# A change to a kernel

A Trainium2 kernel in raw Bass. Each change is traced through the code before it is run; then its result is given, and at the end why.

## The inputs

From the reference program:

~~~python
D_MODEL = 1024
BATCH = 1
SEQ = 512
DEPTH = 1
HEAD_DIM = 64
MIX_WIDTH = D_MODEL
A_WIDTH = D_MODEL // 4
A_HEADS = A_WIDTH // HEAD_DIM
A_DK = HEAD_DIM
A_DV = HEAD_DIM
B_WIDTH = D_MODEL // 2
B_BLOCKS = B_WIDTH // HEAD_DIM
B_CONV = 4
LRU_C = 8.0
C_WIDTH = MIX_WIDTH - A_WIDTH - B_WIDTH
C_HEADS = C_WIDTH // HEAD_DIM
C_DV = HEAD_DIM
C_DK = C_DV // 2
C_GATE_RANK = 16
C_GATE_NORM = 16.0
CHUNK = 64
D_FF = 2688
FFN_CONV = 3
EPS = 1e-6
F_FLOOR = 1e-20
IN_SIZES = (A_HEADS * A_DK, A_HEADS * A_DK, A_HEADS * A_DV, A_HEADS * A_DV,
            B_WIDTH, B_WIDTH,
            C_HEADS * C_DK, C_HEADS * C_DK, C_WIDTH, C_WIDTH, C_GATE_RANK)
IN_SPLITS = tuple(int(s) for s in np.cumsum(IN_SIZES)[:-1])
IN_COLS = int(sum(IN_SIZES))
DEPTH_2 = 2
Q_BLOCK = 128
N_MIXERS = 2
DIFF_HEADS = 8
DIFF_HEAD_DIM = D_MODEL // (2 * DIFF_HEADS)
SB_HEADS = 16
SB_HEAD_DIM = D_MODEL // SB_HEADS
N_GROUPS = 4
EXPERTS_PER_GROUP = 8
N_EXPERTS = N_GROUPS * EXPERTS_PER_GROUP
def setup_inputs(seed=0):
    out = dict(first_inputs(seed))
    for name, value in second_inputs(seed + 1).items():
        if name != "x":
            out[name + "_2"] = value
    return out
def setup_inputs(seed=0):
    import zlib
    import numpy as np
    out = dict(_drawn_inputs(seed))
    spreads = {}
    factors = {'rg_b_a': 4.77,
     'rg_b_x': 3.14,
     'gla_b_gate': 3.288,
     'gla_norm': 2.746,
     'norm1_g_2': 4.777,
     'norm2_g_2': 3.682,
     'diff_lambda_q2_2': 4.326,
     'diff_lambda_k2_2': 8.0,
     'diff_subln_g_2': 6.368,
     'router_group_b_2': 6.657,
     'router_expert_b_2': 7.187,
     'final_norm_g_2': 2.954}
    for name, (base, spread) in spreads.items():
        noise = np.random.default_rng([zlib.crc32(name.encode()), seed]).standard_normal(out[name].shape)
        drawn = base * np.exp(spread * noise) if base else spread * noise
        out[name] = jnp.asarray(drawn.astype(out[name].dtype))
    for name, factor in factors.items():
        out[name] = (out[name] * factor).astype(out[name].dtype)
    return out
~~~

## The kernel

This version passes the check below. Parts that the changes do not touch are left out, as marked.

~~~python
from contextlib import ExitStack, contextmanager
import concourse.bass as bass
from concourse import mybir
ALU = mybir.AluOpType
ACT = mybir.ActivationFunctionType
AX_X = mybir.AxisListType.X
F32 = mybir.dt.float32
I32 = mybir.dt.int32
U8 = mybir.dt.uint8
P = 128
T = 512
TT = T // P
# ... lines 13 to 18 left out
A_TILES, B_TILES = A_W // P, B_W // P
C_DK = 32
B_TAPS, FFN_TAPS = 4, 3
RANK = 16
D_FF = 2688
FT = D_FF // P
# ... lines 25 to 28 left out
DIFF_HEADS, SB_HEADS = 8, 16
# ... lines 30 to 36 left out
EXTRA = 2 * T // BLOCK
# ... lines 38 to 40 left out
RING = 6
# ... lines 42 to 64 left out
class Stream:
    def __init__(self, kit, landed):
        self.kit, self.landed, self.pieces, self.count, self.at = kit, landed, [], [0] * RING, []
# ... lines 68 to 78 left out
    def load(self, sp, n):
        if n >= RING:
            before = self.pieces[n - RING]
            sp.wait_ge(self.kit.used[before.group][before.used], before.used_at)
        for dst, src in self.pieces[n].loads:
            sp.dma_start(dst, src).then_inc(self.landed[n % RING], 16)
# ... lines 85 to 95 left out
    for tt in (0, 1):
# ... lines 97 to 101 left out
    for tt in (1, 3):
# ... lines 103 to 108 left out
    for tt in (2, 3):
# ... lines 110 to 117 left out
    for tt in (0, 2):
# ... lines 119 to 123 left out
def norm_tensor(pe, k, s):
    for tt in range(TT):
        s.after(pe, "xn_act" if tt % 2 else "xn_dve", tt // 2 + 1)
        for c in range(KD):
            mm = pe.transpose(k.ps[:, c, tt * P:(tt + 1) * P], k.xn[:, tt, c::KD], k.ident[:, :])
# ... lines 129 to 135 left out
    for tt in range(TT):
# ... lines 137 to 146 left out
    for tt in range(TT):
# ... lines 148 to 151 left out
        mm = pe.matmul(out, w[:, c, cols], x[:, c, :], start=(c == 0), stop=(c == chunks - 1))
    return mm
def tokens(pe, out, x, tt, w, chunks=KD):
    for c in range(chunks):
        mm = pe.matmul(out, x[:, c, tt * P:(tt + 1) * P], w[:, c, :], start=(c == 0), stop=(c == chunks - 1))
# ... lines 157 to 173 left out
def unit_of(t, kind, i=0, pair=0):
    base = 10 * t
    if kind == "turn":
        return base
    if kind == "state":
        return base + 1
    return base + 2 + (i if t < 2 else 2 * i + pair)
# ... lines 181 to 205 left out
def first_block_tensor(pe, k):
# ... lines 207 to 239 left out
    def unit(t, kind, i, pair):
# ... lines 241 to 247 left out
        if kind == "turn":
            pe.wait_ge(s.prep_ready, PREPS * t + 1)
            for c in range(TT - 1):
                mm = pe.transpose(a[:, c * P:(c + 1) * P], k.kd[:, c * P:(c + 1) * P], k.ident[:, :])
# ... lines 252 to 269 left out
    def out_pair(tile, pair):
# ... lines 271 to 277 left out
        for c in range(TT):
# ... lines 279 to 281 left out
            if c:
                pe.matmul(out, k.q0[:, t % 2, c * P:(c + 1) * P], k.st(t, c - 1)[:, pair * P:(pair + 1) * P],
                          start=True, stop=False, skip_group_check=True)
            for n in range(2):
                v = tile.v[:, c, (head + n) * HEAD:(head + n + 1) * HEAD]
                mm = pe.matmul(out[:, n * HEAD:(n + 1) * HEAD], k.scores(t, 2 * pair + n)[:, c * P:(c + 1) * P], v,
                               start=(c == 0), stop=True, skip_group_check=True)
        mm.then_inc(s.out_done, 1)
    def turn_outputs(ready, emptied, at):
        pe.wait_ge(ready, 1)
        for f in range(2):
            for tt in range(TT):
                mm = pe.transpose(k.ps[:, 2 + f, tt * P:(tt + 1) * P], k.onorm[:, tt, f * P:(f + 1) * P], k.ident[:, :])
            mm.then_inc(s.out_turned, 1)
    def modulate(j):
# ... lines 297 to 304 left out
        for c in range(KD):
            g = c % 4
            mm = pe.matmul(main_bank(k, j)[32 * g:32 * g + 32, :], k.cond[:, c, :], k.w(n)[:, c, :],
                           start=(c < 4), stop=(c >= 4), skip_group_check=True)
# ... lines 309 to 353 left out
        for tt in range(TT):
            bank = 4 * half + tt
            tokens(pe, k.ps[:, bank, :], k.oT, tt, k.w(n)).then_inc(s.w_out_done, 1)
def first_block_scalar(act, k):
# ... lines 358 to 407 left out
    def prep(t, kind, i):
        tile = k.tiles[t]
        if kind == "q0":
# ... lines 411 to 413 left out
            act.activation(k.q0[:, t % 2, :], tile.cum, ACT.Exp).then_inc(s.exp_ready, 1)
# ... lines 415 to 417 left out
        arg = k.arg[:, n % 2, :]
        act.activation(arg, arg, ACT.Exp).then_inc(s.exp_ready, 1)
# ... lines 420 to 427 left out
    act.activation(k.sp_e[:, :], k.cols_of("rg_lambda"), ACT.Abs).then_inc(s.par_act, 1)
    act.wait_ge(s.par_act, 1)
    act.activation(k.sp_e[:, :], k.sp_e[:, :], ACT.Exp, scale=-1.0).then_inc(s.par_act, 1)
    act.wait_ge(s.lb_arg, 1)
    act.activation(k.lb_e[:, :], k.lb_e[:, :], ACT.Exp).then_inc(s.par_act, 1)
# ... lines 433 to 453 left out
    act.activation(k.f2c, k.lfC, ACT.Abs).then_inc(s.par_act, 1)
    act.wait_ge(s.par_act, 5)
    act.activation(k.f2c, k.f2c, ACT.Exp, scale=-1.0).then_inc(s.par_act, 1)
# ... lines 457 to 465 left out
    for j in range(LATE_JOB, JOBS_1):
# ... lines 467 to 470 left out
        if 0 <= t < B_TILES and step == 0:
# ... lines 472 to 476 left out
            act.activation(k.ga[:, t, :], k.ga[:, t, :], ACT.Exp, scale=k.sp8n[:, t:t + 1]).then_inc(s.B_a, 1)
# ... lines 478 to 484 left out
def first_block_vector(dve, k, ch):
# ... lines 486 to 489 left out
    dve.tensor_tensor(k.lb_e[:, :], lb, lb, ALU.subtract).then_inc(s.lb_arg, 1)
# ... lines 491 to 493 left out
    ch.link(dve.tensor_tensor(k.lb[:, :], k.lb_e[:, :], k.lb_e[:, :], ALU.subtract))
# ... lines 495 to 508 left out
        ins = dve.tensor_scalar(f, f, 2.0 ** -60, None, ALU.max)
# ... lines 510 to 516 left out
    def cumulate(t):
        cum = k.tiles[t].cum
        for c in range(TT):
            part = cum[:, c * P:(c + 1) * P]
            ins = dve.tensor_tensor_scan(part, k.ones[:, :], part, 0.0, ALU.mult, ALU.add)
        ins.then_inc(s.cum_ready, 1)
        dve.wait_ge(s.cum_ready, t + 1)
    def prep(t, kind, i):
# ... lines 525 to 528 left out
        if kind == "kd":
            if t:
                dve.wait_ge(s.unit_done, unit_of(t - 1, "turn") + 1)
            ins = dve.tensor_tensor(k.kd[:, :], tile.key, k.arg[:, n % 2, :], ALU.mult)
# ... lines 533 to 535 left out
        else:
# ... lines 537 to 542 left out
            e = k.arg[:, n % 2, :].rearrange("p (s h l) -> p s h l", **seg)
# ... lines 544 to 548 left out
    def empty(t, kind, i=0, pair=0):
# ... lines 550 to 559 left out
        elif kind == "state":
            for c in range(TT - 1):
                m = ch.mark(dve.memset(k.st(t, c), 0.0))
            ch.after(m)
            for c in range(TT - 1):
                for h in range(tile.heads):
# ... lines 566 to 569 left out
                    if c == 0:
                        m = dve.tensor_copy(k.st(t, 0)[r, own], src)
                    else:
                        m = dve.scalar_tensor_tensor(out=k.st(t, c)[r, own], in0=k.st(t, c - 1)[r, own], scalar=k.eL[r, c:c + 1],
# ... lines 574 to 637 left out
    for t in range(B_TILES):
# ... lines 639 to 641 left out
        ch.link(dve.tensor_scalar(out, k.xb[:, t, 3:3 + T], k.col("rg_w", 3 * B_TILES + t), k.col("rg_b", t), ALU.mult, ALU.add))
        for tap in range(B_TAPS - 1):
            ins = dve.scalar_tensor_tensor(out=out, in0=k.xb[:, t, tap:tap + T], scalar=k.col("rg_w", tap * B_TILES + t),
# ... lines 645 to 658 left out
        for tt in range(TT):
# ... lines 660 to 663 left out
def first_block_gpsimd(pool, k):
# ... lines 665 to 667 left out
    def prep(t, kind, i):
# ... lines 669 to 673 left out
        arg = k.arg[:, n % 2, :]
        if kind == "kd":
            pool.wait_ge(s.cum_ready, t + 1)
            c = tile.cum.rearrange("p (c i) -> p c i", c=TT)
            ins = pool.tensor_tensor(arg.rearrange("p (c i) -> p c i", c=TT), c[:, :, P - 1:P].to_broadcast([P, TT, P]), c, ALU.subtract)
        else:
            half = LEVELS[i]
            c = tile.cum.rearrange("p (s h l) -> p s h l", h=2, l=half)
            out = arg.rearrange("p (s h l) -> p s h l", h=2, l=half)
            mid = c[:, :, 0, half - 1:half].to_broadcast([P, T // (2 * half), half])
            pool.tensor_tensor(out[:, :, 0, :], mid, c[:, :, 0, :], ALU.subtract)
            ins = pool.tensor_tensor(out[:, :, 1, :], c[:, :, 1, :], mid, ALU.subtract)
# ... lines 686 to 690 left out
    def softplus():
# ... lines 692 to 705 left out
    softplus()
# ... lines 707 to 775 left out
def ffn_vector(dve, k, ch):
# ... lines 777 to 779 left out
    for c in range(FFN_PIECES):
        for g in gate_tiles(c):
# ... lines 782 to 785 left out
            ch.link(dve.tensor_scalar(out, src[:, 2:2 + T], k.col("ffn_w", 2 * FT + g), k.col("ffn_b", g), ALU.mult, ALU.add))
            ch.link(dve.scalar_tensor_tensor(out=out, in0=src[:, 0:T], scalar=k.col("ffn_w", g), in1=out,
                                             op0=ALU.mult, op1=ALU.add))
            dve.scalar_tensor_tensor(out=out, in0=src[:, 1:1 + T], scalar=k.col("ffn_w", FT + g), in1=out,
# ... lines 790 to 795 left out
        for tt in range(TT):
# ... lines 797 to 833 left out
        for tt in range(TT):
# ... lines 835 to 838 left out
        for tt in range(TT):
# ... lines 840 to 846 left out
def diff_tensor(pe, k, a):
# ... lines 848 to 856 left out
    def turn(i):
# ... lines 858 to 860 left out
        for kt in range(i % TT + 1):
            cols = slice(kt * P, (kt + 1) * P)
            mm = pe.transpose(k.ps[:, 4 + i % 2, cols], k.sm[:, i % 2, 0, cols], k.ident[:, :])
        mm.then_inc(a.turned, 1)
    def values(i):
# ... lines 866 to 869 left out
        for kt in range(qt + 1):
            mm = pe.matmul(k.ps[:, 6 + h % 2, qt * P:(qt + 1) * P], k.aT[:, i % 2, kt * P:(kt + 1) * P],
                           k.v[:, kt, h * P:(h + 1) * P], start=(kt == 0), stop=(kt == qt))
        mm.then_inc(a.valued, 1)
    def turn_head(h):
        pe.wait_ge(a.head_normed, h + 1)
        for tt in range(TT):
            mm = pe.transpose(k.ps[:, 6 + h % 2, tt * P:(tt + 1) * P], k.hd[:, tt * P:(tt + 1) * P], k.ident[:, :])
# ... lines 878 to 890 left out
def diff_scalar(act, k, a):
    for i in range(DIFF_UNITS + 5):
        if i < DIFF_UNITS:
            kw = (i % TT + 1) * P
            act.wait_ge(a.maxed, i + 1)
            for m in range(2):
                buf = k.sm[:, i % 2, m, 0:kw]
                act.activation(buf, buf, ACT.Exp, bias=k.nmax[:, i % 2, m:m + 1], scale=1.0,
                               accum_out=k.esum[:, i % 2, m:m + 1]).then_inc(a.exped, 1)
        if 1 <= i <= DIFF_UNITS:
# ... lines 901 to 903 left out
            if u >= 2:
                act.wait_ge(a.valued, u - 1)
            act.copy(k.aT[:, u % 2, 0:kw], k.ps[:, 4 + u % 2, 0:kw]).then_inc(a.turned_out, 1)
        if i >= 6 and (i - 6) % TT == 0 and (i - 6) // TT < DIFF_HEADS:
            h = (i - 6) // TT
            act.wait_ge(a.valued, TT * h + TT)
# ... lines 910 to 918 left out
def diff_vector(dve, k, a, ch):
# ... lines 920 to 933 left out
    def back(i):
        kw = (i % TT + 1) * P
        dve.wait_ge(a.exped, 2 * i + 2)
# ... lines 937 to 942 left out
                                 op0=ALU.mult, op1=ALU.add).then_inc(a.weighed, 1)
    def head_norm(h):
        sm = k.hsmall
        dve.wait_ge(a.squared, h + 1)
        hd = k.hd[:, :].rearrange("p (t d) -> p t d", t=TT)
        ch.link(dve.tensor_reduce(sm[:, 0, :], hd, AX_X, ALU.add))
        dve.tensor_scalar(sm[:, 1, :], sm[:, 0, :], 1.0 / P, SUBLN_EPS, ALU.mult, ALU.add).then_inc(a.var, 1)
        dve.wait_ge(a.rooted, h + 1)
        ch.link(dve.reciprocal(sm[:, 3, :], sm[:, 2, :]))
        dve.tensor_tensor(hd, k.ps[:, 6 + h % 2, :].rearrange("p (t d) -> p t d", t=TT),
                          sm[:, 3, :].unsqueeze(2).to_broadcast([P, TT, P]), ALU.mult).then_inc(a.head_normed, 1)
    dve.wait_ge(k.s.dist_ready, 1)
    for i in range(DIFF_UNITS + 3):
        if i < DIFF_UNITS:
            front(i)
        if 1 <= i <= DIFF_UNITS:
            back(i - 1)
        if i >= 6 and (i - 6) % TT == 0:
            head_norm((i - 6) // TT)
SB_AT = (0, 512, 1024, 896)
SB_W = 1280
# ... lines 964 to 988 stand in the diff
        if h % 2 == 0 and h >= 4:
            pe.wait_ge(a.oT_out, h // 2 - 1)
        out = k.ps[h % 2 * HEAD:(h % 2 + 1) * HEAD, 6 + h // 2 % 2, :]
        for kt in range(TT):
            mm = pe.matmul(out[:, kt * P:T], k.v[:, kt, h * HEAD:(h + 1) * HEAD], k.tt[:, h % 2, sb_cols(kt)],
                           start=(kt == 0), stop=(kt == TT - 1))
        mm.then_inc(a.valued, 1)
    pe.wait_ge(a.proj_act, QKV_JOBS // 2)
    pe.wait_ge(a.proj_dve, QKV_JOBS // 2)
    for h in range(SB_HEADS + 2):
        if h < SB_HEADS:
            scores(h)
        if 1 <= h <= SB_HEADS:
            sums(h - 1)
        if h >= 2:
# ... lines 1004 to 1048 stand in the diff
            ins.then_inc(a.sp_masked, 1)
        if h:
# ... lines 1051 to 1057 stand in the diff
    pe.wait_ge(m.router_landed, 64)
    for tt in range(TT):
        for c in range(KD):
            mm = pe.matmul(k.ps[:, 0, tt * 36:(tt + 1) * 36], k.hT[:, c, tt * P:(tt + 1) * P], k.rw[:, c, :],
                           start=(c == 0), stop=(c == KD - 1))
    mm.then_inc(m.logits, 1)
    pe.wait_ge(m.chosen, 1)
    for tt in range(TT):
        for src in range(tt + 1):
            lhs = k.before if src == tt else k.ones
            pe.matmul(k.ps[:, 1, tt * E:(tt + 1) * E], lhs[:, :], k.sel[:, src, :], start=(src == 0), stop=(src == tt))
    for src in range(TT):
        mm = pe.matmul(k.ps[:, 2, 0:E], k.ones[:, :], k.sel[:, src, :], start=(src == 0), stop=(src == TT - 1))
    mm.then_inc(m.ranked, 1)
def router_vector(dve, k, m, ch):
    f = k.route
    def first_of(out, values, top, order, n, scratch):
        ch.link(dve.tensor_tensor(scratch, values, top.to_broadcast([P, TT, n]), ALU.is_equal))
        ch.link(dve.tensor_tensor(scratch, scratch, order.unsqueeze(1).to_broadcast([P, TT, n]), ALU.mult))
        ch.link(dve.tensor_reduce(f("top_order")[:, :, 0], scratch, AX_X, ALU.max))
        ch.link(dve.tensor_tensor(out, scratch, f("top_order").to_broadcast([P, TT, n]), ALU.is_equal))
    dve.wait_ge(m.logits, 1)
    lg = f("logits")
# ... lines 1081 to 1085 left out
    dve.tensor_tensor(f("g_exp"), g, gm.to_broadcast([P, TT, GROUPS]), ALU.subtract).then_inc(m.g_diff, 1)
    first_of(f("g_hot"), g, gm, k.iota[:, 0:GROUPS], GROUPS, f("g_tmp"))
    hot = f("g_hot")
    ch.link(dve.tensor_scalar(f("g_tmp"), hot, -1.0, 1e30, ALU.add, ALU.mult))
    em = f("e_mask")
    for tt in range(TT):
# ... lines 1092 to 1103 left out
    dve.tensor_tensor(f("e2")[:, :, 0], v2[:, :, 0], v1[:, :, 0], ALU.subtract).then_inc(m.e_diff, 1)
# ... lines 1105 to 1112 left out
    ch.link(dve.tensor_tensor(f("cmp"), f("count").unsqueeze(2).to_broadcast([P, E, 8]),
                              k.iota[:, 36:44].unsqueeze(1).to_broadcast([P, E, 8]), ALU.is_gt))
    ch.link(dve.tensor_reduce(f("blocks"), f("cmp"), AX_X, ALU.add))
    ch.link(dve.tensor_tensor_scan(f("end"), k.ones[:, 0:E], f("blocks"), 0.0, ALU.mult, ALU.add))
    ch.mark(dve.tensor_scalar(f("first"), k.iota[:, 68:68 + E], float(BLOCK), None, ALU.mult))
    ch.link(dve.tensor_tensor(f("start"), f("end"), f("blocks"), ALU.subtract))
    ch.link(dve.tensor_scalar(f("start"), f("start"), float(BLOCK), float(BLOCK * (E - 1)), ALU.mult, ALU.add))
    ch.link(dve.tensor_tensor(f("start"), f("start"), f("first"), ALU.subtract))
    rank = k.ps[:, 1, 0:TT * E].rearrange("p (t e) -> p t e", t=TT)
    slot, past = f("e_mask"), f("past")
    for tt in range(TT):
        n = ch.mark(dve.scalar_tensor_tensor(out=past[:, tt, :], in0=rank[:, tt, :], scalar=float(BLOCK), in1=f("start"),
                                             op0=ALU.is_ge, op1=ALU.mult))
# ... lines 1126 to 1142 left out
def router_scalar(act, k, m):
    act.wait_ge(m.g_diff, 1)
    act.activation(k.route("g_exp"), k.route("g_exp"), ACT.Exp).then_inc(m.exps, 1)
    act.wait_ge(m.e_diff, 1)
    act.activation(k.route("e2"), k.route("e2"), ACT.Exp).then_inc(m.exps, 1)
# ... lines 1148 to 1150 left out
def moe_sync(sp, k, m, a):
    kinds = ((m.w_gate, m.gate_landed, m.gated), (m.w_up, m.up_landed, m.upped), (m.w_down, m.down_landed, m.downed))
    def weights(kind, b, expert):
        src = kinds[kind][0][bass.ds(expert, 1), :, :].rearrange("a (p k) n -> p (a k n)", p=P)
        sp.dma_start(k.ring[:, 2 * kind + b, :], src).then_inc(kinds[kind][1], 16)
    late = {(a.first_piece + 6 + half) % RING: half for half in range(2)}
    sp.wait_ge(a.proj, QKV_JOBS)
    for slot in sorted(range(RING), key=lambda n: n in late):
        if slot in late:
            sp.wait_ge(a.out, TT * (late[slot] + 1))
        weights(slot // 2, slot % 2, slot % 2)
    n = pair_count(sp, k, m)
    sp.wait_ge(m.scattered, 16 * 2 * TT)
    sp.dma_start(k.xg[:, :], k.x_slots[0:P, :]).then_inc(m.x_landed, 16)
    with sp.Fori(0, n - 1) as i:
        sp.wait_ge(m.x_turned, i + 2)
        sp.dma_start(k.xg[:, :], k.x_slots[bass.ds(i * P + P, P), :]).then_inc(m.x_landed, 16)
        experts = [sp.value_load(k.meta[0:1, bass.ds(i * 2 + 3 + b, 1)], min_val=0, max_val=E - 1) for b in range(2)]
        for kind in range(3):
            sp.wait_ge(kinds[kind][2], i + 2)
# ... lines 1171 to 1173 left out
def moe_tensor(pe, k, m):
# ... lines 1175 to 1178 left out
    with pe.Fori(0, n) as i:
        pe.wait_ge(m.x_landed, i * 16 + 16)
        for c in range(KD):
            mm = pe.transpose(k.ps[:, c // 4, c % 4 * P:(c % 4 + 1) * P], k.xg[:, c::KD], k.ident[:, :])
# ... lines 1183 to 1195 left out
        for c in range(KH):
            mm = pe.transpose(k.ps[:, 4, c * P:(c + 1) * P], k.hid[:, c::KH], k.ident[:, :])
# ... lines 1198 to 1255 left out
    for tt in range(TT):
# ... lines 1257 to 1261 left out
    for tt in range(TT):
# ... lines 1263 to 1267 left out
    for tt in range(TT):
# ... lines 1269 to 1274 left out
PARAM_ROWS = [("ffn_w", FFN_TAPS * FT), ("ffn_b", FT), ("rg_w", B_TAPS * B_TILES), ("rg_b", B_TILES), ("rg_b_a", B_TILES),
              ("rg_b_x", B_TILES), ("rg_lambda", B_TILES), ("lower", A_TILES), ("gla_b", 1), ("subln", 1)]
PARAM_AT = {name: sum(n for _, n in PARAM_ROWS[:i]) for i, (name, _) in enumerate(PARAM_ROWS)}
PARAMS = sum(n for _, n in PARAM_ROWS)
ROUTE = [("logits", 36), ("g_max", 1), ("g_exp", 4), ("g_hot", 4), ("g_tmp", 4), ("top_order", 1), ("e_mask", 32),
         ("e_tmp", 32), ("v1", 1), ("v2", 1), ("hot1", 32), ("hot2", 32), ("past", 32), ("e2", 1), ("g_sum", 1), ("w1", 1), ("w2", 1)]
def make_constants(pool, k, ch):
    s = k.s
    pool.memset(k.ones[:, :], 1.0)
    ch.link(pool.memset(k.ident[:, :], 0.0))
    pool.affine_select(out=k.ident[:, :], in_=k.ident[:, :], compare_op=ALU.not_equal, fill=1.0, base=0,
                       pattern=[[-1, P]], channel_multiplier=1).then_inc(s.ident_ready, 1)
    pool.wait_ge(s.ident_ready, 1)
    pool.affine_select(out=k.before[:, :], in_=k.ones[:, :], compare_op=ALU.is_gt, fill=0.0, base=0,
                       pattern=[[1, P]], channel_multiplier=-1)
    pool.memset(k.xb[:, :, 0:B_TAPS - 1], 0.0).then_inc(s.pads_ready, 1)
    ch.link(pool.memset(k.mask_f[:, :, :], 0.0))
    for i, half in enumerate(LEVELS):
# ... lines 1293 to 1295 left out
        ch.link(pool.affine_select(out=m, in_=m, compare_op=ALU.is_ge, fill=0.0, base=0,
                                   pattern=[[-2 * half, n], [0, half]], channel_multiplier=1))
        ch.link(pool.affine_select(out=m, in_=m, compare_op=ALU.is_ge, fill=0.0, base=half - 1,
                                   pattern=[[2 * half, n], [0, half]], channel_multiplier=-1))
    ch.link(pool.tensor_copy(k.mask_f[:, N_LEVELS - 1, :], k.ident[:, :]))
    pool.tensor_copy(k.masks[:, :, :], k.mask_f[:, :, :]).then_inc(s.masks_ready, 1)
    it = k.iota_i
    for c0, cn, step, base in ((0, GROUPS, -1, GROUPS), (4, E, -1, E), (36, 8, BLOCK, BLOCK), (44, PAIRS, 2, 0), (68, MAX_BLOCKS, 1, 0)):
        ins = pool.iota(it[:, c0:c0 + cn], pattern=[[step, cn]], base=base, channel_multiplier=0)
# ... lines 1305 to 1308 left out
def parameters_vector(dve, k):
    s = k.s
    dve.wait_ge(s.ident_ready, 1)
    dve.tensor_reduce(k.four[:, :], k.ident[:, 0:P:32], AX_X, ALU.add).then_inc(s.four_ready, 1)
    dve.wait_ge(s.rows_turned, 1)
    dve.tensor_copy(k.cols[:, :], k.ps[:, 0, 0:PARAMS]).then_inc(s.cols_ready, 1)
    dve.wait_ge(s.lam_landed, 64)
    dve.tensor_tensor(k.lprod[:, :], k.lvec[:, 0:4:2], k.lvec[:, 1:4:2], ALU.mult).then_inc(s.lam_prod, 1)
    dve.wait_ge(s.lam_exp, 1)
    dve.tensor_tensor(k.lam_neg[:, :], k.lexp[:, 1:2], k.lexp[:, 0:1], ALU.subtract).then_inc(s.lam_diff, 1)
# ... lines 1319 to 1322 left out
def parameters_tensor(pe, k):
    s = k.s
    pe.wait_ge(s.ident_ready, 1)
    pe.wait_ge(s.rows_landed, 16 * len(PARAM_ROWS))
    pe.transpose(k.ps[:, 0, 0:PARAMS], k.rows[0:PARAMS, :], k.ident[0:PARAMS, 0:PARAMS]).then_inc(s.rows_turned, 1)
    pe.wait_ge(s.lam_prod, 1)
    pe.matmul(k.ps[:, 1, 0:2], k.ones[0:HEAD, :], k.lprod[:, :], start=True, stop=True).then_inc(s.lam_sum, 1)
    pe.wait_ge(s.cols_ready, 1)
    pe.wait_ge(s.lam_exp, 1)
def modulation_gpsimd(pool, k):
# ... lines 1333 to 1343 left out
            pool.tensor_scalar(k.mod[:, l, i, :], k.mod[:, l, i, :], 1.0, None, ALU.add).then_inc(s.mod_steps, 1)
    pool.wait_ge(s.mod_steps, 5)
    pool.wait_ge(s.gains_landed, 16 * 6)
    for l in range(2):
        for i, g in ((1, 2 + 2 * l), (3, 3 + 2 * l)):
            ins = pool.tensor_tensor(k.mod[:, l, i, :], k.mod[:, l, i, :], k.gains[:, g, :], ALU.mult)
    ins.then_inc(s.mod_ready, 1)
def distances_gpsimd(pool, k):
    steps = k.s.dist_steps
    pool.iota(k.dist_i, pattern=[[1, T]], base=-(T - P), channel_multiplier=-1).then_inc(steps, 1)
    pool.wait_ge(steps, 1)
    pool.tensor_copy(k.dist, k.dist_i).then_inc(steps, 1)
    pool.wait_ge(steps, 2)
    pool.tensor_scalar(k.sm[:, 0, 0, :], k.dist, -2.0, 0.0, ALU.mult, ALU.max).then_inc(steps, 1)
    pool.wait_ge(steps, 3)
    pool.tensor_tensor(k.dist, k.dist, k.sm[:, 0, 0, :], ALU.add).then_inc(steps, 1)
    pool.wait_ge(steps, 4)
    pool.memset(k.dist[0:CHUNK, T - CHUNK:T], F_SLOPE_MASK).then_inc(steps, 1)
    pool.wait_ge(steps, 5)
def gate_rows(pool, k, l, v, out, tmp, landed, ready):
    pool.dma_start(out, k.mod_rows[l, v:v + 1, :].to_broadcast([P, D])).then_inc(landed, 16)
    pool.dma_start(tmp, k.ada_b[l:l + 1, v * D:(v + 1) * D].to_broadcast([P, D])).then_inc(landed, 16)
    pool.wait_ge(landed, 32)
    pool.tensor_tensor(out, out, tmp, ALU.add).then_inc(ready, 1)
ARENA = 18124
F_SLOPE_MASK = 1e32
def place(k, nc, ctx):
    def sb(name, shape, dt=F32):
        return ctx.enter_context(nc.sbuf_tensor(name, shape, dt))
    k.ring = sb("ring", [P, RING, SLOT_F])
    xbuf = sb("x", [P, TT * D])
    k.x = xbuf[:, :].rearrange("p (t d) -> p t d", t=TT)
    k.hT = sb("hT", [P, KD, T])
    k.oT = k.hT
    arena = sb("arena", [P, ARENA])
    k.ps = ctx.enter_context(nc.psum_tensor("ps", [P, 8, 512], F32))
    def at(off, *shape, base=arena):
        n = 1
        for d in shape:
            n *= d
        flat = base[:, off:off + n]
        if len(shape) == 2:
            return flat.rearrange("p (a b) -> p a b", b=shape[1])
        if len(shape) == 3:
            return flat.rearrange("p (a b c) -> p a b c", b=shape[1], c=shape[2])
        return flat
    k.ident, k.ones, k.before = sb("ident", [P, P]), sb("ones", [P, P]), sb("before", [P, P])
    k.masks = sb("masks", [P, N_LEVELS, P], U8)
    k.cols = sb("cols", [P, PARAMS])
    k.col = lambda name, i: k.cols[:, PARAM_AT[name] + i:PARAM_AT[name] + i + 1]
    k.cols_of = lambda name: k.cols[:, PARAM_AT[name]:PARAM_AT[name] + dict(PARAM_ROWS)[name]]
# ... lines 1395 to 1397 left out
    k.one_col = k.ones[:, 0:1]
# ... lines 1399 to 1411 left out
    k.arg, k.qk = at(0, 2, T, base=xbuf), at(1024, 2, T, base=xbuf)
    k.kd, k.q0, k.kdT = at(2048, T, base=xbuf), at(2560, 2, T, base=xbuf), at(3584, 3, P, base=xbuf)
    k.f2 = k.qk
    k.qA, k.S_late, k.keyA, k.lfA, k.VA = at(0, 2, T), at(0, 2, T), at(1024, 2, T), at(2048, 2, T), at(3072, TT, 512)
    k.bd = at(1024, 8, P).rearrange("p (g t) c -> p g t c", g=2)
    k.ga = at(3072, B_TILES, T)
    k.qC, k.kC, k.lfC, k.VC = at(5120, T), at(5632, T), at(6144, T), at(6656, TT, 512)
    k.xb, k.xc, k.gg = at(8704, B_TILES, T + B_TAPS - 1), at(10764, B_TILES, T), at(12812, B_TILES, T)
    k.S = at(14860, 2, T)
    k.onorm, k.th, k.part = at(15884, TT, 256), at(15884, 2, T), at(16908, T)
    k.f2c = k.th[:, 0, :]
    k.lr = k.lfC[0:RANK, :]
    k.row = at(17420, 512)[0:1, :]
    k.st = lambda t, c: at(3584 + c * P, P, base=xbuf) if t < 2 else at((3584, 3840, 2048)[c], 2 * P, base=xbuf)
    k.rows, k.mask_f = at(17420, P), at(12812, N_LEVELS, P)
    k.iota_i = at(14860, 68 + MAX_BLOCKS).bitcast(I32)
    k.scores = lambda t, h: k.S[:, h % 2, :] if t < 2 or h < 2 else k.S_late[:, h - 2, :]
    k.tiles = [Tile(k, t) for t in range(3)]
    k.actT, k.gpad, k.conv, k.gelu = at(0, FT, T), at(10752, 2, T + FFN_TAPS - 1), at(11780, 2, T), at(12804, 4, T)
    k.gain_1, k.zero = at(14852, D), at(15876, 512)
    k.q, k.k, k.v = at(0, KD, T), at(4096, KD, T), at(8192, TT, D)
    k.dist, k.sm, k.aT, k.hd = at(12288, T), at(12800, 2, 2, T), at(14848, 2, T), at(15872, T)
# ... lines 1434 to 1440 stand in the diff
                                            at(11776, D))
    route_at, off = {}, 12800
    for name, n in ROUTE:
        route_at[name] = at(off, TT, n)
        off += TT * n
    for name, n in (("count", E), ("blocks", E), ("end", E), ("start", E), ("first", E), ("owner", EXTRA), ("slot_f", TT)):
        route_at[name] = at(off, n)
        off += n
    route_at["cmp"] = at(off, E, 8)
    off += E * 8
    k.sel = at(off, TT, E)
    off += TT * E
    k.route = lambda name: route_at[name]
    k.rw = at(off, KD, 36)
    off += KD * 36
    k.rb = at(off, 36)
    off += 36
    k.gate_m, k.gate_m_b = at(off, D), at(off + D, D)
    off += 2 * D
    assert off + D <= ARENA, off
    k.gain_2 = at(off, D)
    k.yg = at(0, 2 * TT, D)
def semaphores(nc, prefix, names):
    return [nc.alloc_semaphore(name=prefix + n) for n in names.split()]
@contextmanager
def part(nc):
    before = nc.snapshot_sems()
    yield
    nc.all_engine_barrier()
    nc.clear_and_free_semaphores(nc.allocated_since(before))
# ... lines 1471 to 1475 left out
def piece(st, src, c0, n, at=0, width=512, chunks=KD):
    view = st.view(len(st.pieces), chunks, width)
    return view[:, :, at:at + n], src[:, :, c0:c0 + n]
def plan_first_block(k, w):
    s, st = "first", k.stream1
    k.w = st.view
    w_in = rows_strided(w["w_in"][0])
    k.w_in_piece, k.ada_piece = {}, {}
    for j in job_order():
        n = len(st.pieces)
        if j in (0, 4, 8, 12):
            st.add([piece(st, w_in, 128 * j, 512)], s, "main_done", job_count(j + 3))
            k.w_in_piece.update({j + i: n for i in range(4)})
        elif j == 16:
            st.add([piece(st, w_in, 2048, 256, 0, 272), piece(st, w_in, 2816, RANK, 256, 272)], s, "main_done", job_count(18))
            k.w_in_piece.update({j + i: n for i in range(3)})
        elif j == 19:
            st.add([piece(st, w_in, 2304, 512)], s, "main_done", job_count(22))
            k.w_in_piece.update({j + i: n for i in range(4)})
        elif j >= ADA_JOB and j % 2 == ADA_JOB % 2:
            a = (j - ADA_JOB) // 2
            l, c = divmod(a, ADA_PIECES // 2)
            st.add([piece(st, rows_strided(w["ada_w"][l]), c * 512, 512)], s, "main_done", job_count(j))
            k.ada_piece[a] = n
    k.w_out_piece = len(st.pieces)
    for half in range(2):
        st.add([piece(st, rows_tiled(w["w_out"][0]), half * 512, 512)], s, "w_out_done", TT * (half + 1))
    k.ffn_piece = len(st.pieces)
    for c in range(FFN_PIECES):
        tiles = gate_tiles(c)
        n = len(tiles) * P
        for name, used in (("ffn_w_gate", "ffn_gate"), ("ffn_w_val", "ffn_val")):
            st.add([piece(st, rows_strided(w[name][0]), c * 512, n, 0, n)], s, used, tiles[-1] + 1)
    k.down_piece = len(st.pieces)
    down = rows_tiled(w["ffn_w_down"][0])
    for half in range(2):
        for r, (c0, n) in enumerate(DOWN_CHUNKS):
            used = ("down_done", TT * (half + 1)) if r == len(DOWN_CHUNKS) - 1 else ("down_piece_used", 2 * half + r + 1)
            st.add([piece(st, down[:, c0:c0 + n, :], half * 512, 512, chunks=n)], s, *used)
def plan_attention(st, a, w_in, w_out):
    for n in range(6):
        st.add([piece(st, rows_strided(w_in), n * 512, 512)], a, "proj", 4 * (n + 1))
    for half in range(2):
        st.add([piece(st, rows_tiled(w_out), half * 512, 512)], a, "out", TT * (half + 1))
def first_block(nc, k, w):
    s = k.s = Kit()
    (s.S_clear, s.four_ready, s.ident_ready, s.pads_ready, s.masks_ready, s.iota_ready, s.pool_chain, s.dve_chain,
     s.rows_landed, s.rows_turned, s.cols_ready, s.lam_landed, s.lam_prod, s.lam_sum, s.lam_exp, s.lam_diff,
     s.lam_ready, s.gains_landed, s.cond_landed, s.small_landed, s.x_landed, s.main_done, s.main_emptied,
# ... lines 1525 to 1529 left out
     s.down_done, s.x2_ready, s.zero_ready, s.slots_clear, s.mod_landed, s.mod_steps, s.mod_ready, s.gain_landed) = semaphores(
        nc, "", """S_clear four_ready ident_ready pads_ready masks_ready iota_ready pool_chain dve_chain rows_landed
        rows_turned cols_ready lam_landed lam_prod lam_sum lam_exp lam_diff lam_ready gains_landed
        cond_landed small_landed x_landed main_done main_emptied unit_done unit_emptied out_done out_turned
        par_act par_pool sp_recip lb_arg cond_ready f_ready ln_ready cum_ready arg_ready exp_ready
        prep_ready A_normed A_emptied C_normed C_emptied gw_ready bd_clear bd_landed conv_ready gelu_ready
        B_tanh B_a B_square B_sqrt B_sqrt_used B_scan oT_pool row_out w_out_done x_again x1_ready ffn_pads
        ffn_gate ffn_gate_out ffn_val ffn_val_out ffn_conv ffn_gelu down_piece_used down_done x2_ready
        zero_ready slots_clear mod_landed mod_steps mod_ready gain_landed""")
    k.used["first"] = {"main_done": s.main_done, "w_out_done": s.w_out_done, "ffn_gate": s.ffn_gate, "ffn_val": s.ffn_val,
                       "down_piece_used": s.down_piece_used, "down_done": s.down_done}
    s.osq, s.ovar, s.oroot = ([nc.alloc_semaphore(name=f"{n}{i}") for i in range(2)] for n in ("osq", "ovar", "oroot"))
    k.norms, (last,) = norm_group(nc, k, "first_", 2, 1)
    for i, n in enumerate(k.norms):
        n.gain, n.shift = (lambda c, i=i: k.gains[:, i, c:c + 1]), (lambda c: 0.0)
    def x_landed(eng):
        eng.wait_ge(s.x_landed, 16)
    def x1(eng):
        eng.wait_ge(s.x1_ready, 8)
    def x2(eng):
        eng.wait_ge(s.x2_ready, 8)
    def gains(eng):
        eng.wait_ge(s.gains_landed, 16 * 6)
    with nc.Block() as block:
        @block.sync
# ... lines 1555 to 1560 stand in the diff
            first_block_gpsimd(pool, k)
            pool.wait_ge(s.prep_ready, 3 * PREPS)
            pool.wait_ge(s.out_done, 4)
            pool.dma_start(k.x, w["x"][0].rearrange("(t p) d -> p t d", p=P)).then_inc(s.x_again, 16)
            pool.wait_ge(s.ffn_pads, 1)
            pool.memset(k.zero, 0.0).then_inc(s.zero_ready, 1)
            pool.dma_start(k.gain_1, w["norm_final"].rearrange("(a d) -> a d", a=1).to_broadcast([P, D])).then_inc(s.gain_landed, 16)
            pool.wait_ge(s.zero_ready, 1)
            for slots in (k.x_slots, k.y_slots):
                dst = slots.rearrange("(p r) (h n) -> p (r h) n", p=P, h=2)
                pool.dma_start(dst, k.zero.unsqueeze(1).to_broadcast([P, 2 * SLOTS // P, 512])).then_inc(s.slots_clear, 16)
            modulation_gpsimd(pool, k)
            pool.wait_ge(s.slots_clear, 32)
        @block.scalar
        def _(act):
            act.dma_start(k.cvec[:, :], w["c"][0].rearrange("(p k) -> p k", p=P)).then_inc(s.cond_landed, 16)
            for name, n in PARAM_ROWS:
                r = k.rows[PARAM_AT[name]:PARAM_AT[name] + n, :]
                act.dma_start(r, w["row_" + name]).then_inc(s.rows_landed, 16)
            for i, name in enumerate(("norm_mix", "norm_ffn")):
                act.dma_start(k.gains[:, i, :], w[name][0].rearrange("(p k) -> p k", p=P)).then_inc(s.gains_landed, 16)
            for l in range(2):
                for i, name in enumerate(("norm1_g", "norm2_g")):
                    act.dma_start(k.gains[:, 2 + 2 * l + i, :], w[name][l].rearrange("(p k) -> p k", p=P)).then_inc(s.gains_landed, 16)
            for i, name in enumerate(("q1", "k1", "q2", "k2")):
                act.dma_start(k.lvec[:, i:i + 1], w["lambda_" + name][0].rearrange("(d a) -> d a", a=1)).then_inc(s.lam_landed, 16)
# ... lines 1587 to 1590 left out
            act.activation(k.lexp[:, :], k.ps[:, 1, 0:2], ACT.Exp).then_inc(s.lam_exp, 1)
# ... lines 1592 to 1601 left out
            first_block_tensor(pe, k)
            norm_tensor(pe, k, k.norms[1])
            ffn_tensor(pe, k)
        @block.vector
        def _(dve):
            ch = Chain(dve, s.dve_chain)
            parameters_vector(dve, k)
            norm_vector(dve, k, k.norms[0], x_landed, gains)
            first_block_vector(dve, k, ch)
            norm_vector(dve, k, k.norms[1], x1, gains)
            ffn_vector(dve, k, ch)
            dve.wait_ge(s.gain_landed, 16)
            row_norm_vector(dve, k, last, x2, k.gain_1, k.x)
def second_block_layer(nc, k, w, out, l):
    s, a, m = Kit(), Kit(), Kit()
    k.s, a.stream, a.first_piece = s, (k.stream1, k.stream2)[l], (k.diff_piece, 0)[l]
    (s.dve_chain, s.dist_steps, s.dist_ready, s.later_ready, s.gain_landed, s.stored) = semaphores(
        nc, f"layer{l}_", """dve_chain dist_steps dist_ready later_ready gain_landed stored""")
    (a.proj, a.proj_act, a.proj_dve, a.out, a.gated, a.x_ready, a.gate_landed, a.gate_ready, a.scored, a.valued,
     a.exped, a.oT_out) = semaphores(
        nc, f"attention{l}_", """proj proj_act proj_dve out gated x_ready gate_landed gate_ready scored valued exped oT_out""")
    if l == 0:
# ... lines 1624 to 1631 stand in the diff
     m.silu, m.h_turned, m.hT_out, m.y_act, m.y_dve, m.y_stored, m.slots_set, m.all_stored, m.gate_rows, m.gate_ready, m.x_ready) = semaphores(
        nc, f"moe{l}_", """router_landed logits g_diff e_diff exps chosen ranked routed scattered x_landed x_turned xT_act
        xT_dve gate_landed up_landed down_landed gated upped downed hidden silu h_turned hT_out y_act y_dve
        y_stored slots_set all_stored gate_rows gate_ready x_ready""")
    m.gathered = [nc.alloc_semaphore(name=f"moe{l}_gathered{t}") for t in range(TT)]
    m.w_gate, m.w_up, m.w_down = (w[n][l] for n in ("expert_w_gate", "expert_w_up", "expert_w_down"))
    (norm1, m.norm), (last,) = norm_group(nc, k, f"layer{l}_", 2, 1)
    a.norm = norm1
    for v, n in enumerate((norm1, m.norm)):
        n.gain = lambda c, v=v: k.mod[:, l, 2 * v + 1, c:c + 1]
        n.shift = lambda c, v=v: k.mod[:, l, 2 * v, c:c + 1]
    gate, gate_b, tmp = (k.gate_diff, k.gate_diff_b, k.tmp_diff) if l == 0 else (k.gate_sb, k.gate_sb_b, k.tmp_sb)
    def from_before(eng):
        pass
    def after_attention(eng):
        eng.wait_ge(a.x_ready, 8)
    def after_moe(eng):
        eng.wait_ge(m.x_ready, TT)
    with nc.Block() as block:
        @block.sync
        def _(sp):
            for n in range(a.first_piece + RING, a.first_piece + 8):
                a.stream.load(sp, n)
            n_pairs, used = moe_sync(sp, k, m, a)
            if l == 0:
                for n in range(RING):
                    if n % 2 == 0:
                        sp.wait_ge(used[n // 2], n_pairs + 1)
                    k.stream2.load(sp, n)
            else:
                last.after(sp, "normed", TT)
                sp.dma_start(out[0].rearrange("(t p) d -> p t d", p=P), k.x).then_inc(s.stored, 16)
                sp.wait_ge(s.stored, 16)
        @block.gpsimd
        def _(pool):
            if l == 0:
                distances_gpsimd(pool, k)
                a.norm.after(pool, "turned", KD)
                gate_rows(pool, k, l, 2, gate, gate_b, a.gate_landed, a.gate_ready)
# ... lines 1671 to 1677 stand in the diff
                pool.wait_ge(a.summed, SB_HEADS)
                gate_rows(pool, k, l, 2, gate, gate_b, a.gate_landed, a.gate_ready)
            pool.wait_ge(m.routed, 1)
            gate_rows(pool, k, l, 5, k.gate_m, k.gate_m_b, m.gate_rows, m.gate_ready)
            if l == 1:
                gain = w["final_norm_g"].rearrange("(a d) -> a d", a=1).to_broadcast([P, D])
                pool.wait_ge(m.gate_ready, 1)
                pool.dma_start(k.gain_2, gain).then_inc(s.gain_landed, 16)
            moe_gpsimd(pool, k, m)
        @block.scalar
        def _(act):
            norm_scalar(act, k, norm1, from_before)
            qkv_scalar(act, k, a)
            (diff_scalar, sb_scalar)[l](act, k, a)
            after_attention(act)
            act.dma_start(k.rw[:, :, 0:GROUPS], rows_strided(w["router_group_w"][l])).then_inc(m.router_landed, 16)
            act.dma_start(k.rw[:, :, GROUPS:36], rows_strided(w["router_expert_w"][l])).then_inc(m.router_landed, 16)
            act.dma_start(k.rb[:, 0:GROUPS], w["router_group_b"][l:l + 1].to_broadcast([P, GROUPS])).then_inc(m.router_landed, 16)
            act.dma_start(k.rb[:, GROUPS:36], w["router_expert_b"][l:l + 1].rearrange("a g e -> a (g e)").to_broadcast([P, E]))                .then_inc(m.router_landed, 16)
            norm_scalar(act, k, m.norm, after_attention)
            router_scalar(act, k, m)
            moe_scalar(act, k, m)
            if l == 1:
                row_norm_scalar(act, k, last, after_moe)
        @block.tensor
        def _(pe):
# ... lines 1704 to 1710 stand in the diff
            router_tensor(pe, k, m)
            moe_tensor(pe, k, m)
        @block.vector
        def _(dve):
            ch = Chain(dve, s.dve_chain)
            norm_vector(dve, k, norm1, from_before, from_before)
            qkv_vector(dve, k, a)
            if l == 0:
                diff_vector(dve, k, a, ch)
            else:
                sb_vector(dve, k, a)
            out_proj_vector(dve, k, a, gate, tmp)
            norm_vector(dve, k, m.norm, after_attention, from_before)
            router_vector(dve, k, m, ch)
            moe_vector(dve, k, m)
            combine_vector(dve, k, m, ch)
            if l == 1:
                dve.wait_ge(s.gain_landed, 16)
                row_norm_vector(dve, k, last, after_moe, k.gain_2, k.x)
def two_block_kernel(nc, w, out):
    with ExitStack() as ctx:
        k = Kit()
# ... lines 1733 to 1739 left out
        k.stream1, k.stream2 = (Stream(k, [ctx.enter_context(nc.semaphore(f"ring{i}_{n}")) for n in range(RING)]) for i in range(2))
# ... lines 1741 to 1769 left out
def kernel(**inputs):
# ... lines 1771 to 1781 left out
    out = nc.dram_tensor("out", (1, T, D), F32, kind="ExternalOutput").ap()
# ... lines 1783 to 1785 left out
~~~

## The check

Each version is built for the chip and then run in the instruction-level simulator with its race detector on. The run must end, and the outputs must be finite and agree with the reference within bounds. A version can fail by a data race, a semaphore race, a deadlock, NaN or inf, wrong values, a read of memory that it has not written, or a refusal by the build. The simulator fills memory that was never written with NaN and refuses most reads of bytes that still belong to an earlier tile. The race detector takes semaphore waits and drains, with what follows from them, as order. Queue order serves between TensorE's matmuls and transposes, except in the row-tile case below; on another engine it does not order a compute instruction's write after an earlier compute instruction's read, whatever the distance. It also counts as data races, when nothing orders them, two engines on one PSUM bank and 32-partition quadrant, reads included; two matmuls from different row tiles of one tiling mode into one bank and quadrant; and two Pool instructions in which different Q7 cores both read or both write the same 16 partitions, the cores being counted from each operand's start partition. A wait on an engine's compute instruction covers its earlier compute instructions. Most reads of SBUF or PSUM bytes last written under another tensor's name are refused, padding included.

## Change 1, to the kernel above

~~~diff
--- before.py
+++ after.py
@@ -964,25 +964,24 @@
 def sb_cols(kt, frm=None):
     frm = kt if frm is None else frm
     return slice(SB_AT[kt] + (frm - kt) * P, SB_AT[kt] + (TT - kt) * P)
+def sb_scores(k, h):
+    return k.ps[:, 3 * (h % 2):3 * (h % 2) + 3, :].rearrange("p b n -> p (b n)")
 def sb_tensor(pe, k, a):
-    z, between = k.ps[:, 0:3, :].rearrange("p b n -> p (b n)"), k.ps[:, 3:6, :].rearrange("p b n -> p (b n)")
     def scores(h):
-        if h:
-            pe.wait_ge(a.log_sig, h)
+        if h >= 2:
+            pe.wait_ge(a.exped, h - 1)
         r = slice(h % 2 * HEAD, (h % 2 + 1) * HEAD)
         for kt in range(TT):
-            mm = pe.matmul(z[:, sb_cols(kt)], k.k[r, h // 2, kt * P:(kt + 1) * P], k.q[r, h // 2, kt * P:T],
-                           start=True, stop=True)
+            mm = pe.matmul(sb_scores(k, h)[:, sb_cols(kt)], k.k[r, h // 2, kt * P:(kt + 1) * P],
+                           k.q[r, h // 2, kt * P:T], start=True, stop=True)
         mm.then_inc(a.scored, 1)
     def sums(h):
         pe.wait_ge(a.sp_masked, h + 1)
-        if h:
-            pe.wait_ge(a.arg, h)
         for kt in range(TT):
             for st in range(kt, TT):
-                lhs = k.later[:, :] if st == kt else k.ones[:, :]
-                mm = pe.matmul(between[:, sb_cols(kt, st)], lhs, k.sp[:, sb_cols(st)],
-                               start=(st == kt), stop=(st == TT - 1))
+                lhs = k.minus_later if st == kt else k.minus_ones
+                mm = pe.matmul(sb_scores(k, h)[:, sb_cols(kt, st)], lhs, k.sp[:, sb_cols(st)],
+                               start=False, stop=True, skip_group_check=True)
         mm.then_inc(a.summed, 1)
     def values(h):
         pe.wait_ge(a.a_masked, h + 1)
@@ -1004,45 +1003,36 @@
             values(h - 2)
     pe.wait_ge(a.oT_out, SB_HEADS // 2)
 def sb_scalar(act, k, a):
-    z = k.ps[:, 0:3, :].rearrange("p b n -> p (b n)")[:, 0:SB_W]
     for h in range(SB_HEADS + 2):
         if h < SB_HEADS:
             act.wait_ge(a.scored, h + 1)
             if h:
                 act.wait_ge(a.softplus, h)
-            act.activation(k.ln[:, :], z, ACT.Abs).then_inc(a.steps, 1)
+            act.activation(k.ln[:, :], sb_scores(k, h)[:, 0:SB_W], ACT.Abs).then_inc(a.steps, 1)
             act.wait_ge(a.steps, 2 * h + 1)
             act.activation(k.ln[:, :], k.ln[:, :], ACT.Exp, scale=-1.0).then_inc(a.steps, 1)
             act.wait_ge(a.steps, 2 * h + 2)
             act.activation(k.ln[:, :], k.ln[:, :], ACT.Ln, bias=k.one_col, scale=1.0).then_inc(a.logged, 1)
         if 1 <= h <= SB_HEADS:
-            act.wait_ge(a.arg, h)
-            buf = k.tt[:, (h - 1) % 2, :]
-            act.activation(buf, buf, ACT.Exp).then_inc(a.exped, 1)
+            act.wait_ge(a.summed, h)
+            if h >= 3:
+                act.wait_ge(a.valued, h - 2)
+            act.activation(k.tt[:, (h - 1) % 2, :], sb_scores(k, h - 1)[:, 0:SB_W], ACT.Exp).then_inc(a.exped, 1)
         if h >= 3 and h % 2 == 1:
             pair = (h - 3) // 2
             act.wait_ge(a.valued, 2 * pair + 2)
             act.copy(k.oT[:, pair, :], k.ps[:, 6 + pair % 2, :]).then_inc(a.oT_out, 1)
 def sb_vector(dve, k, a):
-    z = k.ps[:, 0:3, :].rearrange("p b n -> p (b n)")[:, 0:SB_W]
-    between = k.ps[:, 3:6, :].rearrange("p b n -> p (b n)")[:, 0:SB_W]
-    for h in range(SB_HEADS + 1):
+    for h in range(SB_HEADS):
+        dve.wait_ge(a.logged, h + 1)
         if h:
-            buf = k.tt[:, (h - 1) % 2, :]
             dve.wait_ge(a.summed, h)
-            dve.tensor_tensor(buf, buf, between, ALU.subtract).then_inc(a.arg, 1)
-        if h < SB_HEADS:
-            dve.wait_ge(a.logged, h + 1)
-            dve.scalar_tensor_tensor(out=k.sp[:, :], in0=z, scalar=0.0, in1=k.ln[:, :], op0=ALU.max, op1=ALU.add)\
-                .then_inc(a.softplus, 1)
-            dve.wait_ge(a.softplus, h + 1)
-            if h >= 2:
-                dve.wait_ge(a.valued, h - 1)
-            dve.tensor_tensor(k.tt[:, h % 2, :], z, k.sp[:, :], ALU.subtract).then_inc(a.log_sig, 1)
+        dve.scalar_tensor_tensor(out=k.sp[:, :], in0=sb_scores(k, h)[:, 0:SB_W], scalar=0.0, in1=k.ln[:, :],
+                                 op0=ALU.max, op1=ALU.add).then_inc(a.softplus, 1)
 def sb_gpsimd(pool, k, a):
     for h in range(SB_HEADS + 1):
         if h < SB_HEADS:
-            pool.wait_ge(a.log_sig, h + 1)
+            pool.wait_ge(a.softplus, h + 1)
             for kt in range(TT):
                 diag = k.sp[:, SB_AT[kt]:SB_AT[kt] + P]
                 ins = pool.tensor_tensor(diag, diag, k.before[:, :], ALU.mult)
@@ -1051,7 +1041,8 @@
             pool.wait_ge(a.exped, h)
             for kt in range(TT):
                 diag = k.tt[:, (h - 1) % 2, SB_AT[kt]:SB_AT[kt] + P]
-                ins = pool.tensor_tensor(diag, diag, k.before[:, :], ALU.mult)
+                ins = pool.affine_select(out=diag, in_=diag, compare_op=ALU.is_gt, fill=0.0, base=0,
+                                         pattern=[[1, P]], channel_multiplier=-1)
             ins.then_inc(a.a_masked, 1)
 def router_tensor(pe, k, m):
     hT_ready(pe, m.norm)
@@ -1434,7 +1425,8 @@
     k.dist_i = at(12800, T).bitcast(I32)
     k.nmax, k.esum, k.hsmall = at(17408, 2, 4), at(17416, 2, 5), at(17426, 4, TT)
     k.gate_diff, k.gate_diff_b, k.tmp_diff = at(16384, D), at(12800, D), at(12800, 2, 512)
-    k.ln, k.sp, k.tt, k.later = at(12288, SB_W), at(13568, SB_W), at(14848, 2, SB_W), at(17408, P)
+    k.ln, k.sp, k.tt = at(12288, SB_W), at(13568, SB_W), at(14848, 2, SB_W)
+    k.minus_ones, k.minus_later = at(17408, P), at(17536, P)
     k.gate_sb, k.gate_sb_b, k.tmp_sb = at(12288, D), at(13568, D), at(14848, 2, 512)
     k.big = at(4096, EXTRA * E)
     k.xg, k.xT, k.sg, k.hid, k.hTt, k.ys = (at(8192, D), at(9216, KD, P), at(10240, HID), at(10752, HID), at(11264, KH, P),
@@ -1555,6 +1547,10 @@
         def _(sp):
             sp.dma_start(k.x, w["x"][0].rearrange("(t p) d -> p t d", p=P)).then_inc(s.x_landed, 16)
             for n in range(k.diff_piece + RING):
+                if n == 1:
+                    sp.wait_ge(s.rows_landed, 16 * len(PARAM_ROWS))
+                    sp.wait_ge(s.gains_landed, 16 * 6)
+                    sp.wait_ge(s.lam_landed, 64)
                 k.stream1.load(sp, n)
         @block.gpsimd
         def _(pool):
@@ -1624,8 +1620,8 @@
         (a.biased, a.maxed, a.weighed, a.turned, a.turned_out, a.squared, a.var, a.rooted, a.head_normed, a.head_turned) = semaphores(
             nc, "diff_", """biased maxed weighed turned turned_out squared var rooted head_normed head_turned""")
     else:
-        (a.steps, a.logged, a.softplus, a.log_sig, a.sp_masked, a.summed, a.arg, a.a_masked) = semaphores(
-            nc, "sb_", """steps logged softplus log_sig sp_masked summed arg a_masked""")
+        (a.steps, a.logged, a.softplus, a.sp_masked, a.summed, a.a_masked) = semaphores(
+            nc, "sb_", """steps logged softplus sp_masked summed a_masked""")
     k.used[("diff", "sb")[l]] = {"proj": a.proj, "out": a.out}
     (m.router_landed, m.logits, m.g_diff, m.e_diff, m.exps, m.chosen, m.ranked, m.routed, m.scattered, m.x_landed,
      m.x_turned, m.xT_act, m.xT_dve, m.gate_landed, m.up_landed, m.down_landed, m.gated, m.upped, m.downed, m.hidden,
@@ -1671,7 +1667,9 @@
                 pool.wait_ge(a.gate_ready, 1)
                 pool.memset(k.sm[:, 0, 0, 0:1], 0.0).then_inc(s.dist_ready, 1)
             else:
-                pool.affine_select(out=k.later, in_=k.ones[:, :], compare_op=ALU.is_gt, fill=0.0, base=0,
+                pool.memset(k.minus_ones, -1.0).then_inc(s.later_ready, 1)
+                pool.wait_ge(s.later_ready, 1)
+                pool.affine_select(out=k.minus_later, in_=k.minus_ones, compare_op=ALU.is_ge, fill=0.0, base=0,
                                    pattern=[[-1, P]], channel_multiplier=1).then_inc(s.later_ready, 1)
                 sb_gpsimd(pool, k, a)
                 pool.wait_ge(a.softplus, SB_HEADS)
@@ -1704,7 +1702,7 @@
             norm_tensor(pe, k, norm1)
             qkv_tensor(pe, k, a)
             if l == 1:
-                pe.wait_ge(s.later_ready, 1)
+                pe.wait_ge(s.later_ready, 2)
             (diff_tensor, sb_tensor)[l](pe, k, a)
             out_proj_tensor(pe, k, a)
             norm_tensor(pe, k, m.norm)
~~~

### Trace

1. The hunks, in order.
- `sb_scores(k, h)`: PSUM banks 0-2 for even h, 3-5 for odd h. `scores` waits on `a.exped >= h-1`; `sums` loses its `a.arg` wait and accumulates `minus_later`/`minus_ones` times `k.sp` onto the scores with `start=False`.
- `sb_scalar`: Abs reads `sb_scores(h)`; Exp reads `sb_scores(h-1)` into `k.tt`, after `summed >= h` and `valued >= h-2`.
- `sb_vector`: only the softplus remains, after `logged >= h+1` and `summed >= h`.
- `sb_gpsimd`: the `k.sp` mask waits on `softplus`; the `k.tt` mask becomes `affine_select`.
- Layout: `minus_ones` at 17408, `minus_later` at 17536.
- First-block sync: three waits before ring piece 1.
- Semaphores `log_sig` and `arg` go.
- Pool builds both constants; `later_ready` counts to 2 and PE waits for 2.

2. Layout of the scores. `sb_cols(kt)` gives kt0 0:512, kt1 512:896, kt2 1024:1280, kt3 896:1024. So kt0 fills the first bank, kt1 and kt3 share the second, kt2 takes half of the third. Every output lies in one bank, and columns 0:1280 are all written before the Abs reads them.

3. Written-bits in `scores`. All four matmuls carry `start=True`, in order kt 0, 1, 2, 3, each with 128 output partitions (`k.k[r, h // 2, kt * P:(kt + 1) * P]` has 128 columns). The Trainium skill, PSUM — Partial Sum Buffer, states that a `first_mm` matmul clears the bits, not the data, over the whole 2 KiB bank on the quadrants it writes, and that a matmul without it overwrites where the bit is clear. For h = 0:
- kt0 clears bank 0, sets columns 0:512.
- kt1 clears bank 1, sets its columns 0:384.
- kt2 clears bank 2, sets 0:256.
- kt3 clears bank 1 again, on all four quadrants, and sets only 384:512.
After `scores`, bank 1 columns 0:384 hold kt1's z with bits clear. The Abs and the softplus still read correct data.

4. Does `sums` add onto z everywhere? It runs with `start=False` throughout.
- kt0: st 0..3 write 0:512, 128:512, 256:512, 384:512; bits set, all add.
- kt1: st = 1 writes `sb_cols(1, 1)` = 512:896, bank 1 columns 0:384, bits clear. It overwrites z with `minus_later.T @ sp`. st = 2 (640:896) and st = 3 (768:896) then add.
- kt2 (1024:1280, 1152:1280) and kt3 (896:1024): bits set, all add.
No matmul between kt3's scores and this one touches the bank: PE order is scores(h), scores(h+1) in the other three banks, sums(h). Key tile 1 therefore ends with minus the cumulative softplus alone, and z is lost. The same holds for h = 7 in bank 4 and h = 15 in bank 4. The simulator follows these bits, so the loss is on every schedule.

5. Size of the error. The Exp for keys 128..255 against queries 128..511 yields the intended weight times exp(-z). The exponent is minus a sum of non-negative softplus values, so the result lies in [0, 1] and stays finite. All 16 heads lose the score term on a quarter of the keys, which reaches `k.oT` and the output as finite, wrong values.

6. The intended arithmetic elsewhere. `minus_later` keeps -1 where p - j >= 0, so the sum includes the key itself: z - sp - (later sums), matching the removed `z - sp` and `buf - between`. `k.sp` is masked before use; `k.before` keeps j - p > 0, and at kept positions the own term survives. At masked positions the exponent is unbounded z; `affine_select` with `pattern=[[1, P]], channel_multiplier=-1`, `is_gt` fills 0 there rather than multiplying. An inf on the way would need z above about 88; the input scale of q and k is not printed.

7. PSUM ordering per head, trips h = 0, 2, 15.
- ACT Abs(h) follows `scored >= h+1`; DVE's read follows `logged >= h+1`, an ACT increment after Abs(h), so the two reads do not collide.
- sums(h) follows `sp_masked >= h+1`, which follows `softplus >= h+1`, so both reads are done before PE writes.
- Exp(h) follows `summed >= h+1` (loop index h+1).
- scores(2) waits `exped >= 1`, the Exp of head 0, last reader of banks 0-2; scores(15) waits `exped >= 14`, head 13.
- Exp(h-1) on ACT and softplus(h) on DVE use different bank triples.

8. Row tiles. scores(h) uses operand partitions 0:64 or 64:128. Even and odd heads now write different banks, so two row tiles of that mode never share one. sums(h) reaches its banks after scores(h) through `scored`, `logged`, `softplus`, `sp_masked`; scores(h+2) follows sums(h) through `summed`, `exped`.

9. SBUF buffers.
- `k.ln`: Abs(h) waits `softplus >= h`, which covers DVE's read and, through `logged`, Ln(h-1).
- `k.sp`: softplus(h) waits `summed >= h`, PE's read for h-1, itself after Pool's mask.
- `k.tt[(h-1)%2]`: at h = 3 the Exp of head 2 waits `valued >= 1`, values(0), which waited `a_masked >= 1`; at h = 16 `valued >= 14` covers head 13.
- Pool: the four `affine_select` calls touch disjoint columns, start at partition 0, so each core keeps its own 16 partitions.

10. Does the order deadlock? PE runs scores0; scores1, sums0; scores2, sums1, values0. ACT runs chain0; chain1, Exp0; chain2, Exp1. chain1 needs `scored` 2 and `softplus` 1, both free of Exp0. Exp0 needs sums0, which needs Pool's mask0 only. scores2 needs Exp0. softplus1 needs `logged` 2 and `summed` 1. Pool runs mask0; mask1, ttmask0, with mask1 after softplus1. chain2 needs scores2 and softplus1. The cycle advances, and the tail ends with `summed` 16, `exped` 16, `valued` 16, `oT_out` 8 at h = 17.

11. Removed waits. `gate_rows` overwrites `k.ln` and `k.sp` after `softplus >= 16` and `summed >= 16`, which cover their last readers. Each semaphore keeps one incrementing engine. The first write of `k.tt` by ACT follows `scored`.

12. Constants. 17408 + 128 = 17536 abuts `minus_later`, which ends at 17664 < 18124; `k.tt` ends at 14848 + 2560 = 17408. `pool.wait_ge(s.later_ready, 1)` orders the memset before the select, and PE waits for 2. In layer 1 `k.gain_2` overlaps these bytes; Pool loads it after `m.routed`. Earlier users lie in layer 0 and in the first block; the lines that separate the layers are left out.

13. First-block sync waits. The ACT DMAs for rows, gains and lambdas are issued at the head of the scalar block with no wait; 160, 96 and 64 are the full counts, so they are met.

14. Weighing. No race or deadlock shows in the printed lines. One fault is certain: kt3's `start=True` clears the bits of the bank shared with kt1, so `sums` overwrites kt1's scores. An overflow at masked positions is only possible and needs very large scores. The forecast is a run that ends with finite, wrong outputs.

Verdict before the run: it gives wrong values (chance of passing: 5 in 100).

### Result

The version produced NaN or inf.

~~~text
NonfiniteError: dt.float32@ps_set:[[4096, 128], [1, 1280]]_acted has 10 nonfinite elements, 0.006103515625%
~~~

## Trying a fix

The message names 10 nonfinite results of one activation over [128, 1280] of `ps`; only Abs and Exp in `sb_scalar` have that shape. Abs keeps finite scores finite, so Exp overflowed. Step 6 named the condition, which step 14 weighed too low. Where query j <= key p, masked `k.sp` adds nothing to the diagonal sum, so the exponent is bare z; above about 88 it becomes inf before `affine_select` can zero it. The removed subtraction of unmasked `k.sp` bounded it at 0. The repair must lower those scores before Exp: an identity matmul in `sums` adds -1e6 there, needing no further pass or buffer turn. Step 4's separate fault also remains: kt 3 must not clear kt 1's bits, so it takes `start=False`.

~~~diff
--- before.py
+++ after.py
@@ -974,9 +974,11 @@
         for kt in range(TT):
             mm = pe.matmul(sb_scores(k, h)[:, sb_cols(kt)], k.k[r, h // 2, kt * P:(kt + 1) * P],
-                           k.q[r, h // 2, kt * P:T], start=True, stop=True)
+                           k.q[r, h // 2, kt * P:T], start=(kt != 3), stop=True, skip_group_check=True)
         mm.then_inc(a.scored, 1)
     def sums(h):
         pe.wait_ge(a.sp_masked, h + 1)
         for kt in range(TT):
+            pe.matmul(sb_scores(k, h)[:, SB_AT[kt]:SB_AT[kt] + P], k.ident[:, :], k.minus_masked,
+                      start=False, stop=True, skip_group_check=True)
             for st in range(kt, TT):
                 lhs = k.minus_later if st == kt else k.minus_ones
@@ -1427,5 +1429,5 @@
     k.gate_diff, k.gate_diff_b, k.tmp_diff = at(16384, D), at(12800, D), at(12800, 2, 512)
     k.ln, k.sp, k.tt = at(12288, SB_W), at(13568, SB_W), at(14848, 2, SB_W)
-    k.minus_ones, k.minus_later = at(17408, P), at(17536, P)
+    k.minus_ones, k.minus_later, k.minus_masked = at(17408, P), at(17536, P), at(17664, P)
     k.gate_sb, k.gate_sb_b, k.tmp_sb = at(12288, D), at(13568, D), at(14848, 2, 512)
     k.big = at(4096, EXTRA * E)
@@ -1672,4 +1674,6 @@
                 pool.affine_select(out=k.minus_later, in_=k.minus_ones, compare_op=ALU.is_ge, fill=0.0, base=0,
                                    pattern=[[-1, P]], channel_multiplier=1).then_inc(s.later_ready, 1)
+                pool.wait_ge(s.later_ready, 2)
+                pool.tensor_scalar(k.minus_masked, k.minus_later, 1e6, None, ALU.mult).then_inc(s.later_ready, 1)
                 sb_gpsimd(pool, k, a)
                 pool.wait_ge(a.softplus, SB_HEADS)
@@ -1703,5 +1707,5 @@
             qkv_tensor(pe, k, a)
             if l == 1:
-                pe.wait_ge(s.later_ready, 2)
+                pe.wait_ge(s.later_ready, 3)
             (diff_tensor, sb_tensor)[l](pe, k, a)
             out_proj_tensor(pe, k, a)
~~~

Masked exponents fall near -1e6 and Exp gives 0; kept positions gain exactly 0. kt 3 finds its columns' bits clear after kt 1's start and overwrites, leaving kt 1's bits set for `sums`. The constant ends at 17792, below 18124, and `later_ready` reaches 3 before PE reads it. The remaining risks are an overlap in left-out lines and rounding in the accumulated exponent; a pass is likely. Chance of passing: 86 in 100.

The patched version passed the check.

The run confirms the two repairs together; the hunk for the bits and the one for the exponent were not tested apart, and the patched version was not run on a chip. The patch cures the fault with four more matmuls per head and 128 more arena columns. "the exponent is bare z" is false for key tile 1, which had lost z. `affine_select` stays, though Exp already gives 0 there.

## Why change 1 failed

The check's rule decides: an inf in an activation's result fails, even where a mask would replace it later. Before the change `z - sp` was formed before Pool's mask (`pool.wait_ge(a.log_sig, h + 1)`), which bounded masked positions too.

On a chip `affine_select` with `fill=0.0` would likely replace these values before `values` reads them (not run), so only the checker objects. The lost scores of steps 3 and 4 would be wrong on a chip too, by the Trainium skill, PSUM — Partial Sum Buffer.

The trace in hindsight. Step 6 reached the place: "At masked positions the exponent is unbounded z". It then closed with "the input scale of q and k is not printed". Part of it is: `'norm1_g_2': 4.777` likely scales the norm that feeds both q and k, about 22.8 on z. Step 6 also matched the new arithmetic to `z - sp` only at kept positions. By step 4, "unbounded z" holds for key tiles 0, 2 and 3 only.

Step 14 ranked the overflow as "only possible" under the lost scores. Wrong values are judged at the end of the run, an inf in the Exp's result stops it on the way, and 3 × 8256 = 24768 positions per head were exposed. Steps 3 and 4 agree with the skill page, and the patched version mends their fault too; the wrong values that step 5 draws from them were never shown by a run of their own.

To carry over. When a change alters what an Exp, or any other step that can overflow, reads and a mask is applied after it, bound its input at the masked positions too; the printed input factors help to tell how large it may become. An overflow there is met before any wrong final value.
